# A change to a kernel

A Trainium2 kernel in raw Bass. Each change is traced through the code before it is run; then its result is given, and at the end why.

## The inputs

From the reference program:

~~~python
D_MODEL = 1024
BATCH = 1
SEQ = 1024
DEPTH = 1
CTX_LEN = 256
GRID_W = 64
N_MIXERS = 3
ALPHA = (2 * DEPTH) ** 0.25
BETA = (8 * DEPTH) ** -0.25
LN_EPS = 1e-6
RMS_EPS = 1e-6
N_MOD = 6
FFN_HIDDEN = -(-8 * D_MODEL // (3 * 256)) * 256
POOL_WINDOWS = (2, 4, 8, 16)
N_POOL_GROUPS = len(POOL_WINDOWS)
POOL_GROUP_DIM = D_MODEL // N_POOL_GROUPS
HGRN_HEAD_DIM = 128
HGRN_HEADS = D_MODEL // HGRN_HEAD_DIM
HGRN_CHUNK = 64
NA_HEAD_DIM = 64
NA_HEADS = D_MODEL // NA_HEAD_DIM
NA_ROWS = 8
NA_COLS = 16
NA_QBLOCK = 16
NA_KBAND = 32
N_POOL_LAYERS = len(range(0, DEPTH, N_MIXERS))
N_HGRN_LAYERS = len(range(1, DEPTH, N_MIXERS))
N_NA_LAYERS = len(range(2, DEPTH, N_MIXERS))
DEPTH_2 = 2
EPS = 1e-6
DA_HEADS = 8
DA_QK_DIM = 64
DA_V_DIM = 2 * DA_QK_DIM
DA_WIDTH = DA_HEADS * DA_V_DIM
Q_BLOCK = 128
ML_HEADS = 4
ML_QK_DIM = 128
ML_V_DIM = 256
ML_WIDTH = ML_HEADS * ML_V_DIM
ML_CHUNK = 128
CONV_WIDTH = 4
SG_GROUPS = 8
SG_CHUNK = 128
SG_WIDTH = 2 * D_MODEL
def setup_inputs(seed=0):
    out = dict(first_inputs(seed))
    for name, value in second_inputs(seed + 1).items():
        if name != "x":
            out[name + "_2"] = value
    return out
def setup_inputs(seed=0):
    import zlib
    import numpy as np
    out = dict(_drawn_inputs(seed))
    spreads = {}
    factors = {'pool_scale': 8.0,
     'l0_b_igate_2': 64.0,
     'l0_conv_b_2': 4.337,
     'l0_lambda_k2_2': 7.049,
     'l1_sg_norm_g_2': 3.525}
    for name, (base, spread) in spreads.items():
        noise = np.random.default_rng([zlib.crc32(name.encode()), seed]).standard_normal(out[name].shape)
        drawn = base * np.exp(spread * noise) if base else spread * noise
        out[name] = __import__('jax').numpy.asarray(drawn.astype(out[name].dtype))
    for name, factor in factors.items():
        out[name] = (out[name] * factor).astype(out[name].dtype)
    return out
~~~

## The kernel

This version passes the check below. Parts that the changes do not touch are left out, as marked.

~~~python
import math
from contextlib import ExitStack
import numpy as np
import concourse.bass as bass
from concourse import mybir
F32 = mybir.dt.float32
F32R = mybir.dt.float32r
BF16 = mybir.dt.bfloat16
ALU = mybir.AluOpType
ACT = mybir.ActivationFunctionType
AX_X = mybir.AxisListType.X
P = 128
T = 1024
HALF = 512
QUARTER = 256
D = 1024
KT = D // P
F_TILES = 2816 // P
N_MOD = 6
DA_HEADS, DA_QK, DA_V = 8, 64, 128
# ... lines 21 to 26 left out
ALPHA = 2.0 ** 0.25
# ... lines 28 to 41 left out
IN_ML = IN_DA + 4 * DA_HEADS
# ... lines 43 to 46 left out
C_GATES = F_TILES - 2
# ... lines 48 to 54 left out
OUT_DA = F_TILES
OUT_ML = OUT_DA + DA_HEADS
OUT_SG = OUT_ML + 2 * ML_HEADS
NORM_AT = 24640
GATE_STEPS = 4 + 3 * NC
LAST_ON_POOL = KT + 5
# ... lines 61 to 69 stand in the diff
    return (1, 0) if step in (5, 7) else (0, 1)
def half_of(e):
    return slice(e * HALF, (e + 1) * HALF)
def da_blocks(tile, e, odd):
    return tile[:, half_of(e)].rearrange("p (a s q) -> p a s q", s=2, q=P)[:, :, odd, :]
def turned_slots(i, part):
    lo, hi = 4 * part, min(4 * part + 4, i + 1)
    return slice(2 * lo + (i + 1) % 2, 2 * hi - i % 2, 2), hi - lo
# ... lines 78 to 87 left out
    return LATE_SQUARES.index((norm, n)) if norm in (3, 4) else n
def pair_event(t, late):
    return 2 * t + 1 if not late else t if t < 2 * KT else 2 * t - (2 * KT - 1)
class Beat:
    def __init__(self, sem, per=1, prime=0, first=0, base=0):
        self.sem, self.per, self.prime, self.first, self.base = sem, per, prime, first, base
    def at(self, turn, event=None):
        event = self.per - 1 if event is None else event
        return (turn - self.first) * self.per + (self.base + self.prime * self.per + event + 1)
def build(nc, x_t, params, mod_w, pool_w, w_in, w_c, edges, w_spatial, b_spatial, out):
    with ExitStack() as ctx:
        base = (nc.sbuf_base + 63) // 64 * 64
# ... lines 100 to 108 left out
        all_hi = fixed("slab_hi", [P, 3, KT, P], F32R)
        all_lo = fixed("slab_lo", [P, 3, KT, P], F32R)
# ... lines 111 to 116 left out
        h_hi = fixed("h_hi", [P, KT, T], F32R)
        h_lo = fixed("h_lo", [P, KT, T], F32R)
# ... lines 119 to 133 left out
        res_b0 = fixed("res_b0", [P, KT])
# ... lines 135 to 149 left out
        resid = fixed("resid", [P, KT, T])
# ... lines 151 to 172 left out
        TP = T + 2 * PAD
# ... lines 174 to 183 left out
        ffn_p1, ffn_p5, ffn_g = (take(f"ffn_{n}", [P, HALF])[0] for n in ("p1", "p5", "g"))
        ffn_u, o_u = take("ffn_u", [P, HALF])
        ffn_c = take("ffn_c", [P, HALF])[0]
        ffn_0 = take("ffn_0", [P, T], at=o_u)[0]
        ffn_s1, ffn_s2, ffn_s4 = (take(f"ffn_s{n}", [P, HALF])[0] for n in (1, 2, 4))
        ffn_hi0, o_h0 = take("ffn_hi0", [P, T], F32R)
        ffn_lo0 = take("ffn_lo0", [P, T], F32R)[0]
        t4_raw = take("t4_raw", [P, KT // 2, HALF], at=o_h0)[0]
# ... lines 192 to 195 left out
        (t1_hi, o_t1), (t1_lo, o_t1l) = (take(f"t1_{n}", [P, KT // 2, HALF], F32R) for n in ("hi", "lo"))
        (t2_hi, _), (t2_lo, o_t2l) = (take(f"t2_{n}", [P, KT // 2, HALF], F32R) for n in ("hi", "lo"))
        t1_raw, t2_raw = (take(f"t{n}_raw", [P, KT // 2, HALF], at=o)[0] for n, o in ((1, o_t1l), (2, o_t2l)))
        ffn_hi1, ffn_lo1 = (take(f"ffn_{n}1", [P, T], F32R, at=o_t1 + 4 * T * i)[0] for i, n in enumerate(("hi", "lo")))
        ffn_hi, ffn_lo = (ffn_hi0, ffn_hi1), (ffn_lo0, ffn_lo1)
        ffn_half = (ffn_c, ffn_p5)
        def first_input(n):
            e, k = divmod(n, KT)
            if e == 0:
                return (t1_raw if k < KT // 2 else t4_raw)[:, k % (KT // 2), :]
# ... lines 206 to 213 stand in the diff
            return {A11: raw[0][:, lo], S1: ffn_s1[:], A12: raw[0][:, hi], S3: raw[1][:, lo], S4: ffn_s4[:], S2: ffn_s2[:],
                    A22: raw[1][:, hi], OUT_0: raw[C][:, lo], OUT_1: raw[C][:, hi]}[j]
        take = overlay(acc_base)
        g_i, g_f, g_a, g_cum, g_u, g_max, g_d = (
# ... lines 218 to 264 left out
        ps = ctx.enter_context(nc.psum_tensor("ps", [P, 4 * T], F32))
        PS = [ps[:, n * T:(n + 1) * T] for n in range(4)]
# ... lines 267 to 271 left out
        BANK = [ps[:, n * HALF:(n + 1) * HALF] for n in range(8)]
# ... lines 273 to 282 left out
        def beat(name, per=1, prime=0, first=0):
            return Beat(ctx.enter_context(nc.semaphore(name)), per, prime, first)
        def after(earlier, total, per=1):
            return Beat(earlier.sem, per, base=total)
        in_load = [beat(f"in_load{s}", 16) for s in range(2)]
        c_load = beat("c_load", 16)
# ... lines 289 to 292 left out
        out_ev = beat("out_ev", 2 * KT, 1)
# ... lines 294 to 307 left out
        s_lo = [beat(f"s_lo{b}", KT) for b in range(2)]
        post_h = [beat(f"post_h{b}", KT) for b in range(2)]
        n_fuse = beat("n_fuse", 6)
        n_res, n_gain = beat("n_res", KT), beat("n_gain", 2 * KT)
# ... lines 312 to 322 stand in the diff
        a_vtr, a_vh, a_vl = beat("a_vtr", 2), beat("a_vh", 2), beat("a_vl", 2)
        a_score, a_max, a_exp = beat("a_score", 16), beat("a_max", 16), beat("a_exp", 16)
        a_rec, a_nr, a_p0, a_mix = beat("a_rec", 8), beat("a_nr", 8), beat("a_p0", 8), beat("a_mix", 8)
        a_tr, a_hi_d, a_lo_d = beat("a_tr", 12), beat("a_hi_d", 12), beat("a_lo_d", 12)
        a_pv, a_o, a_sq, a_r = beat("a_pv", 2), beat("a_o", 4), beat("a_sq", 4), beat("a_r", 2)
# ... lines 328 to 337 stand in the diff
        m_den, m_rd, m_hm = beat("m_den", 1 + 2 * NC), beat("m_rd", NC), beat("m_hm", NC)
        m_ot, m_otr, m_so, m_g = beat("m_ot", 2), beat("m_otr", 2), beat("m_so", 2), beat("m_g")
        m_ss, m_std, m_r, m_n = beat("m_ss", 8), beat("m_std"), beat("m_r"), beat("m_n", 8)
        m_ntr, m_z, m_y, m_yh, m_yl = beat("m_ntr", 2), beat("m_z", 2), beat("m_y", 2), beat("m_yh", 2), beat("m_yl", 2)
# ... lines 342 to 345 left out
        w_s, w_h, w_l = beat("w_s", 1, 1), beat("w_h", 1, 1), beat("w_l", 1, 1)
# ... lines 347 to 349 left out
        block = ctx.enter_context(nc.Block())
        @block.sync
        def _(sp):
            def load_in(n, slot, row=None):
                sp.wait_ge(in_split.sem, in_split.at(n - 2))
                sp.dma_start(raw[slot][:], w_in[bass.ds(n if row is None else row, 1)].rearrange("a p t -> p (a t)"))\
                  .then_inc(in_load[slot].sem, 16)
            def load_c(n, source, row):
                sp.wait_ge(c_split.sem, c_split.at(n - 1))
                sp.dma_start(raw[C][:], source[bass.ds(row, 1)].rearrange("a p t -> p (a t)"))\
                  .then_inc(c_load.sem, 16)
            sp.dma_start(par[:], params).then_inc(par_ld.sem, 16)
            for n in range(MOD_BLOCKS):
                if n >= MOD_BUFFERS:
                    sp.wait_ge(mod_mm.sem, mod_mm.at(n - MOD_BUFFERS))
                if n in X_BEFORE:
                    half = X_BEFORE.index(n)
                    tiles = slice(half * KT // 2, (half + 1) * KT // 2)
                    sp.dma_start(resid[:, tiles, :], x_t[:, tiles, :]).then_inc(x_ld[half].sem, 16)
                sp.dma_start(mod_big[n % MOD_BUFFERS][:], mod_w[MOD_ORDER[n]]).then_inc(mod_ld[n % MOD_BUFFERS].sem, 16)
            for s in range(2):
                sp.dma_start(raw[s][:], w_in[s]).then_inc(in_load[s].sem, 16)
# ... lines 372 to 389 stand in the diff
            sp.wait_ge(r_lo.sem, r_lo.at(LAST_F, A22))
            load_in(IN_FFN_OUT + 1, 1)
            load_c(C_GATES, w_c, C_GATES)
            for s in range(8):
                load_in(IN_DA + s, s % 2)
            with sp.Fori(1, DA_HEADS - 1) as h:
# ... lines 396 to 403 left out
            def load_head(h, last=False):
                n, row = IN_ML + 8 * h + 2, IN_ML + 10 * h + 2
# ... lines 406 to 423 left out
            def load_set(g, last=False):
                for n in range(3 if last else 4):
                    sp.wait_ge(in_split.sem, in_split.at(T_SV + 4 * g + (n - 3)))
# ... lines 427 to 429 left out
            sp.wait_ge(c_split.sem, c_split.at(TC_SV - 1))
# ... lines 431 to 452 left out
            for e in range(2):
                for k in range(KT):
                    n = e * KT + k
                    done, turn = (post_h[1], n) if n < LAST_ON_POOL else (post_h[0], n - LAST_ON_POOL)
# ... lines 457 to 460 left out
        def _(pool):
# ... lines 462 to 481 left out
            def split(n, slot, load, load_value, hi_done, used, done, fused=None):
                pool.wait_ge(load.sem, load_value)
                pool.wait_ge(used.sem, used.at(n - used.prime))
                hi = whi[slot][:].rearrange("p k f -> p (k f)")
# ... lines 486 to 495 left out
            def split_low(use, ns=range(1, 2 * KT, 2)):
                for n in ns:
                    e, k = divmod(n, KT)
                    pool.wait_ge(s_hi.sem, s_hi.at(use, n))
                    pool.tensor_tensor(h_lo[:, k, half_of(e)], input_tile(use, n), h_hi[:, k, half_of(e)].bitcast(F32),
                                       ALU.subtract).then_inc(s_lo[n % 2].sem, 1)
            def residual(use, ns=range(1, 2 * KT, 2)):
                for n in ns:
# ... lines 504 to 506 left out
                    pool.tensor_tensor(tile, tile, acc[:, k, half_of(e)], ALU.add).then_inc(post_h[1].sem, 1)
# ... lines 508 to 520 left out
            def low_part(hi_done, done, turn, low, src, high):
                pool.wait_ge(hi_done.sem, hi_done.at(turn))
                pool.tensor_tensor(low[:], src[:], high[:].bitcast(F32), ALU.subtract).then_inc(done.sem, 1)
            def weight_sums(f):
                for load in in_load:
                    pool.wait_ge(load.sem, load.at(f))
                a21 = block_source(S3)
                pool.tensor_tensor(ffn_s1[:], a21, block_source(A22), ALU.add).then_inc(r_sum.sem, 1)
                pool.wait_ge(r_sum.sem, r_sum.at(f, 0))
                pool.tensor_tensor(a21, block_source(A11), a21, ALU.subtract).then_inc(r_sum.sem, 1)
                pool.tensor_tensor(ffn_s2[:], ffn_s1[:], block_source(A11), ALU.subtract).then_inc(r_sum.sem, 1)
# ... lines 532 to 540 stand in the diff
                pool.tensor_tensor(ffn_c[:], ffn_c[:], ffn_g[:], ALU.mult).then_inc(f_mul.sem, 1)
                pool.wait_ge(f_silu.sem, f_silu.at(f, 1))
                pool.tensor_tensor(ffn_p5[:], ffn_p5[:], ffn_p1[:], ALU.mult).then_inc(f_mul.sem, 1)
            def hidden_low(f, dst):
                for e in range(2):
                    pool.wait_ge(f_hi.sem, f_hi.at(f, e))
                    pool.tensor_tensor(ffn_lo[dst][:, half_of(e)], ffn_half[e][:], ffn_hi[dst][:, half_of(e)].bitcast(F32),
                                       ALU.subtract).then_inc(f_lo.sem, 1)
            def input_difference(k):
# ... lines 550 to 585 stand in the diff
            for j in (A11, S1, A12, S3):
                block_low(LAST_F, 0, j)
            hidden_product(LAST_F - 1)
            for j in (S4, S2):
                block_low(LAST_F, 0, j)
            hidden_low(LAST_F - 1, 0)
            block_low(LAST_F, 0, A22)
            for s in range(2):
                pool.wait_ge(r_mm.sem, r_mm.at(LAST_F, (S3, S2)[s]))
                split_in(IN_FFN_OUT + s, s, IN_FFN_OUT // 2)
            hidden_product(LAST_F)
            hidden_low(LAST_F, 1)
            def gate_exponents():
                pool.wait_ge(g_dve.sem, GATE_STEPS)
                by_chunk = lambda col: col.to_broadcast([ML_HEADS, NC, CHUNK])
                pool.tensor_tensor(g_d[:], g_max[:], by_chunk(g_m[:, 0:NC].unsqueeze(2)), ALU.subtract).then_inc(g_exp.sem, 1)
                pool.tensor_tensor(g_d2[:], g_cum[:], g_max[:], ALU.add).then_inc(g_exp.sem, 1)
                pool.tensor_tensor(g_d3[:], g_u[:], by_chunk(g_max[:, :, CHUNK - 1:CHUNK]), ALU.subtract).then_inc(g_exp.sem, 1)
            pool.wait_ge(r_mm.sem, r_mm.at(LAST_F))
# ... lines 605 to 695 left out
        def _(pe):
            pe.sem_inc(in_mm.sem, in_mm.prime)
            pe.sem_inc(c_mm.sem, c_mm.prime)
            def three(dst, w_h, w_l, r_h, r_l, first, last):
                pe.matmul(dst, w_h, r_h, start=first, stop=False, skip_group_check=True)
                pe.matmul(dst, w_h, r_l, start=False, stop=False, skip_group_check=True)
                return pe.matmul(dst, w_l, r_h, start=False, stop=last, skip_group_check=True)
# ... lines 703 to 809 left out
            def mod_block(n):
# ... lines 811 to 813 left out
                for k in range(KT):
                    row = k % 4 * 32
# ... lines 816 to 881 left out
            def first_squares(k):
                if k in (1, 2, 3, 5):
                    square_part(0, 1, 4 + (1, 2, 3, 5).index(k))
# ... lines 885 to 888 left out
            FFN_BANK = {A11: BANK[4], S1: BANK[6], A12: BANK[4], S3: BANK[7], S4: BANK[6], S2: BANK[5], A22: BANK[7]}
            FFN_INPUT = {A11: (h_hi[:, low_k, 0:HALF], h_lo[:, low_k, 0:HALF]), A12: (h_hi[:, high_k, 0:HALF], h_lo[:, high_k, 0:HALF]),
                         S4: (h_hi[:, high_k, HALF:T], h_lo[:, high_k, HALF:T]), A22: (h_hi[:, low_k, HALF:T], h_lo[:, low_k, HALF:T]),
# ... lines 892 to 899 stand in the diff
                        pe.wait_ge(ready[0].sem, ready[0].at(ready[1] + k))
# ... lines 901 to 942 stand in the diff
                    ffn_in(2 * j + (1 + b), b)
                    ffn_out(2 * j + (1 + b), b)
            ffn_in(LAST_F, 0)
            slabs = [(b, ffn_hi[b], ffn_lo[b]) for b in range(2)]
            pe.wait_ge(f_silu.sem, f_silu.at(LAST_F, 0))
            pe.wait_ge(f_u.sem, f_u.at(LAST_F))
            pe.wait_ge(f_c.sem, f_c.at(LAST_F, 2))
            for b in range(2):
                pe.wait_ge(in_split.sem, in_split.at(IN_FFN_OUT + b))
                pe.wait_ge(f_lo.sem, f_lo.at(F_TILES - 2 + b))
                out_pass(F_TILES - 2, 0, b * KT, slabs[b:b + 1], True, nothing)
            def ffn_means(d):
                if d < 2:
                    for k in range(4 * d, 4 * d + 4):
                        pe.wait_ge(out_ev.sem, out_ev.at(F_TILES - 2, KT + k))
# ... lines 958 to 960 left out
                if d >= 3:
                    pe.wait_ge(out_ev.sem, out_ev.at(F_TILES - 1, 2 * (d - 3) + 1))
# ... lines 963 to 966 left out
            for k in range(5, KT):
                pe.wait_ge(out_ev.sem, out_ev.at(F_TILES - 1, 2 * k + 1))
# ... lines 969 to 1008 left out
            def da_scores(h, i):
# ... lines 1010 to 1020 left out
                for t0 in range(0, (i + 1) * P, HALF):
                    t1 = min(t0 + HALF, (i + 1) * P)
                    diagonal = t1 == (i + 1) * P
                    for n, (q, k) in enumerate(((q_hi, k_hi), (q_hi, k_lo), (q_lo, k_hi))):
                        for c in range(2):
                            rows = slice(c * DA_QK, (c + 1) * DA_QK)
# ... lines 1027 to 1069 left out
            def da_head(h, first=False, last=False):
# ... lines 1071 to 1110 left out
                for i in range(4, KT):
# ... lines 1112 to 1125 left out
                    if not last and i >= 5:
                        before = (a_ql, a_ql, a_kl)[i - 5]
# ... lines 1128 to 1386 left out
        def _(act):
# ... lines 1388 to 1448 left out
            def mean_out(norm, e):
                act.wait_ge(n_mean_mm.sem, n_mean_mm.at(norm, e))
                act.activation(mean_q[e][:], stat_bank[norm][e], ACT.Copy, scale=1.0 / D).then_inc(n_mean.sem, 1)
# ... lines 1452 to 1455 left out
            def root_shifted(e):
                act.wait_ge(n_fuse.sem, n_fuse.at(0, 3 * e + 2))
                act.activation(std_q[e][:], mean_q[e][:], ACT.Sqrt, bias=shift_mean[:, 0:1], scale=1.0 / D).then_inc(n_std.sem, 1)
            def shift(n):
# ... lines 1460 to 1462 left out
                act.activation(tile, tile, ACT.Identity, bias=par_col("ln_b1", k)).then_inc(n_out.sem, 1)
            def square_sum(norm, n, event):
                e, k = divmod(n, KT)
                act.wait_ge(out_ev.sem, event)
# ... lines 1467 to 1471 left out
            def save_residual(e):
                act.dma_start(res_scr[:, :, half_of(e)], resid[:, :, half_of(e)]).then_inc(spill.sem, 16)
            def split_high(use, n):
                e, k = divmod(n, KT)
                act.wait_ge(s_tmp.sem, s_tmp.at(use, n))
                act.activation(h_hi[:, k, half_of(e)], input_tile(use, n), ACT.Copy).then_inc(s_hi.sem, 1)
# ... lines 1478 to 1486 left out
                square_centred(0, n)
            mod_read(11)
            square_centred(0, KT + 2)
# ... lines 1490 to 1504 stand in the diff
                    act.wait_ge(f_om.sem, f_om.at(f - 2, (KT - 1, 2 * KT - 1)[j - S4]))
                block_high(f, b, j)
            for n in range(2 * KT):
                e, k = divmod(n, KT)
# ... lines 1509 to 1515 stand in the diff
                split_high(0, n)
            def turned_high(done, value, dst, src):
                act.wait_ge(done.sem, value)
                act.activation(dst, src, ACT.Copy).then_inc(t_hi.sem, 1)
            def copy_first(f, first=False):
                act.wait_ge(r_mm.sem, r_mm.at(f, A11))
                if not first:
                    act.wait_ge(f_mul.sem, f_mul.at(f - 1))
                act.activation(ffn_p1[:], BANK[4], ACT.Copy).then_inc(f_pc.sem, 1)
            def copy_fifth(f, first=False):
                act.wait_ge(r_mm.sem, r_mm.at(f, S1))
                if not first:
                    act.wait_ge(f_lo.sem, f_lo.at(f - 1))
                act.activation(ffn_p5[:], BANK[6], ACT.Copy).then_inc(f_pc.sem, 1)
            def gate_first(f):
                act.wait_ge(r_mm.sem, r_mm.at(f, A12))
                act.activation(ffn_g[:], BANK[4], ACT.Silu).then_inc(f_silu.sem, 1)
            def gate_second(f):
                act.wait_ge(f_c.sem, f_c.at(f, 0))
                act.activation(ffn_p1[:], ffn_p1[:], ACT.Silu).then_inc(f_silu.sem, 1)
            def hidden_high(f, dst):
                if dst == 0:
                    act.wait_ge(f_om.sem, f_om.at(f - 1))
                for e in range(2):
                    act.wait_ge(f_mul.sem, f_mul.at(f, e))
                    act.activation(ffn_hi[dst][:, half_of(e)], ffn_half[e][:], ACT.Copy).then_inc(f_hi.sem, 1)
# ... lines 1542 to 1570 stand in the diff
                hidden_high(f - 1, 0)
                ring_high(f, b, S2)
            def ffn(f, b):
                copy_first(f)
                ring_high(f, b, A22)
                copy_fifth(f)
                ring_high(f, b, OUT_0)
                gate_first(f)
                ring_high(f, b, OUT_1)
                ring_high(f + 1, 1 - b, A11)
                ring_high(f + 1, 1 - b, S1)
                gate_second(f)
# ... lines 1583 to 1585 left out
            with act.Fori(1, F_TILES // 2 - 1) as j:
# ... lines 1587 to 1945 left out
        def _(dve):
# ... lines 1947 to 1970 left out
            def window(k):
# ... lines 1972 to 1976 left out
                src, lo, hi = xpad[k % 3], 0, TP
                for n in range(levels):
                    back, ahead = (1, 0) if n == 0 else (2 ** (n - 1), 2 ** (n - 1))
                    lo, hi = lo + back, hi - ahead
# ... lines 1981 to 2051 left out
            def split_low(use, n):
                e, k = divmod(n, KT)
                dve.wait_ge(s_hi.sem, s_hi.at(use, n))
                dve.tensor_tensor(h_lo[:, k, half_of(e)], input_tile(use, n), h_hi[:, k, half_of(e)].bitcast(F32),
                                  ALU.subtract).then_inc(s_lo[0].sem, 1)
            def low_done(n):
                dve.wait_ge(s_lo[n % 2].sem, s_lo[n % 2].at(0, n // 2))
            def input_sums(k):
                low_done(KT + k)
                dve.wait_ge(t1_sum.sem, t1_sum.at(k))
                dve.wait_ge(s_tmp.sem, s_tmp.at(0, 3 * KT // 2 + k))
                third, second = first_input(KT + k), first_input(3 * KT // 2 + k)
                dve.tensor_tensor(third, second, third, ALU.subtract).then_inc(t_sum.sem, 1)
                low_done(3 * KT // 2 + k)
                dve.wait_ge(t_sum.sem, t_sum.at(2 * k))
                dve.tensor_tensor(second, second, first_input(k), ALU.subtract).then_inc(t_sum.sem, 1)
            def input_fourth(k):
                low_done(KT // 2 + k)
                dve.wait_ge(t_sum.sem, t_sum.at(2 * k + 1))
                dve.tensor_tensor(t4_raw[:, k, :], t4_raw[:, k, :], first_input(3 * KT // 2 + k), ALU.subtract).then_inc(t_sum.sem, 1)
            def turned_low(turn, dst, src, high):
                dve.wait_ge(t_hi.sem, t_hi.at(turn))
                dve.tensor_tensor(dst, src, high.bitcast(F32), ALU.subtract).then_inc(t_low.sem, 1)
# ... lines 2075 to 2081 left out
            for e in range(2):
                for k in range(KT):
                    gain(0, resid, k, e, "ln_g0", n_out)
                    if e == 0 and k in (1, 2, 4, 6):
                        center(0, KT + 4 + (1, 2, 4, 6).index(k))
                    if e == 0 and k == 5:
# ... lines 2088 to 2100 stand in the diff
                    for e in range(2):
                        add_half(PS[2 + d % 2], slab, o, d, e, gain, to, done, e)
            def add_half(src, slab, o, d, e, gain=None, to=acc, done=c_mm, n=0):
                cols = slice(e * HALF, (e + 1) * HALF)
# ... lines 2105 to 2107 left out
                    dve.wait_ge(done.sem, done.at(slab))
                if gain is not None:
                    ins = dve.scalar_tensor_tensor(to[:, d, cols], src[:, cols], gain[:, d:d + 1], to[:, d, cols], ALU.mult, ALU.add)
# ... lines 2111 to 2118 stand in the diff
                dve.tensor_tensor(ffn_p5[:], BANK[7], ffn_p5[:], ALU.add).then_inc(f_y.sem, 1)
            def ffn_hidden(f):
                dve.wait_ge(r_mm.sem, r_mm.at(f, S2))
                dve.wait_ge(f_lo.sem, f_lo.at(f - 1))
                dve.tensor_tensor(ffn_u[:], BANK[5], ffn_p1[:], ALU.add).then_inc(f_u.sem, 1)
                dve.wait_ge(f_u.sem, f_u.at(f))
                dve.tensor_tensor(ffn_p1[:], BANK[6], ffn_u[:], ALU.add).then_inc(f_c.sem, 1)
                dve.wait_ge(f_y.sem, f_y.at(f))
# ... lines 2127 to 2162 stand in the diff
                    ffn(2 * j + (1 + b))
            ffn_upper(LAST_F)
            ffn_hidden(LAST_F)
            def add_tile(o, e, t, late, slab=None, gain=None, to=acc, done=in_mm):
# ... lines 2167 to 2171 left out
                src, dst = BANK[4 + t % 4], to[:, d, half_of(e)]
                if gain is not None:
                    ins = dve.scalar_tensor_tensor(dst, src, gain[:, d:d + 1], dst, ALU.mult, ALU.add)
                else:
                    ins = dve.tensor_tensor(dst, src, dst, ALU.add)
                ins.then_inc(out_ev.sem, 1 if late and t < 2 * KT else 2)
            def ffn_add(e, t, slab=None):
                add_tile(F_TILES - 2, e, t, True, slab, g2, resid)
            dve.wait_ge(out_ev.sem, out_ev.at(F_TILES - 3))
# ... lines 2181 to 2190 left out
            def mean_square(e):
# ... lines 2192 to 2194 left out
                dve.scalar_tensor_tensor(mean_q[e][:], cross_bank[e], 2.0, mean_q[e][:], ALU.mult, ALU.add).then_inc(n_fuse.sem, 1)
# ... lines 2196 to 2629 left out
def kernel(**inputs):
# ... lines 2631 to 2660 left out
    ffn_in, w0, w1 = a["ffn_w_in"][0], a["l0_w_in_2"], a["l1_w_in_2"]
# ... lines 2662 to 2718 left out
~~~

## The check

Each version is built for the chip and then run in the instruction-level simulator with its race detector on. The run must end, and the outputs must be finite and agree with the reference within bounds. A version can fail by a data race, a semaphore race, a deadlock, NaN or inf, wrong values, a read of memory that it has not written, or a refusal by the build. The simulator fills memory that was never written with NaN and refuses most reads of bytes that still belong to an earlier tile. The race detector takes semaphore waits and drains, with what follows from them, as order. Queue order serves between TensorE's matmuls and transposes, except in the row-tile case below; on another engine it does not order a compute instruction's write after an earlier compute instruction's read, whatever the distance. It also counts as data races, when nothing orders them, two engines on one PSUM bank and 32-partition quadrant, reads included; two matmuls from different row tiles of one tiling mode into one bank and quadrant; and two Pool instructions in which different Q7 cores both read or both write the same 16 partitions, the cores being counted from each operand's start partition. A wait on an engine's compute instruction covers its earlier compute instructions. Most reads of SBUF or PSUM bytes last written under another tensor's name are refused, padding included.

## Change 1, to the kernel above

~~~diff
--- before.py
+++ after.py
@@ -61,9 +61,17 @@
 N_RING, N_BLOCKS, N_PROD = 6, 9, 7
 A11, S1, A12, S3, S4, S2, A22, OUT_0, OUT_1 = range(N_BLOCKS)
 LAST_F = F_TILES - 1
+FIRST_ORDER = (A11, S3, A12, A22, OUT_0, OUT_1)
+FIRST_SKIP = N_BLOCKS - len(FIRST_ORDER)
 FIRST_PAIR = IN_FFN_OUT - 2
-def ring_slot(b, j):
-    return (N_BLOCKS * b + j + 4) % N_RING
+def is_first(f):
+    return isinstance(f, int) and f == 1
+def block_event(f, j):
+    return FIRST_ORDER.index(j) + FIRST_SKIP if is_first(f) else j
+def first_event(j):
+    return j + FIRST_SKIP
+def ring_slot(f, b, j):
+    return ((FIRST_ORDER.index(j) if is_first(f) else N_BLOCKS * b + j) + 4) % N_RING
 DA_TILES = {3: (0, 1), 4: (2, 3), 5: (4, 5), 6: (6,), 7: (7,)}
 def da_halves(d):
     step = next(i for i in DA_TILES if d in DA_TILES[i])
@@ -206,8 +214,8 @@
             return (t3_raw if k < KT // 2 else t2_raw)[:, k % (KT // 2), :]
         def input_tile(use, n):
             return first_input(n) if use == 0 else tmp[n % 4][:]
-        def ring(tile, b, j):
-            q = ring_slot(b, j)
+        def ring(tile, f, b, j):
+            q = ring_slot(f, b, j)
             return tile[:, q // 2, q % 2 * (KT // 2):(q % 2 + 1) * (KT // 2), :]
         def block_source(j):
             lo, hi = slice(0, HALF), slice(HALF, T)
@@ -312,11 +320,12 @@
         spill, refill, acc_zero = beat("spill", 32), beat("refill", 16), beat("acc_zero")
         store = beat("store", 16)
         f_silu, f_mul, f_hi, f_lo = beat("f_silu", 2), beat("f_mul", 2), beat("f_hi", 2), beat("f_lo", 2)
-        r_hi, r_lo, r_sum, r_mm = (beat(f"r_{n}", per, first=1) for n, per in (("hi", N_BLOCKS), ("lo", N_BLOCKS), ("sum", 4), ("mm", N_PROD)))
-        f_om, f_pc, f_y = beat("f_om", 2 * KT), beat("f_pc", 2, first=1), beat("f_y", first=1)
-        f_u, f_c = beat("f_u", first=1), beat("f_c", 3, first=1)
+        r_hi, r_lo = (Beat(ctx.enter_context(nc.semaphore(f"r_{n}")), N_BLOCKS, first=1, base=-FIRST_SKIP) for n in ("hi", "lo"))
+        r_mm = Beat(ctx.enter_context(nc.semaphore("r_mm")), N_PROD, first=1, base=-FIRST_SKIP)
+        r_sum, f_om, f_pc, f_y = beat("r_sum", 4, first=2), beat("f_om", 2 * KT), beat("f_pc", 2, first=2), beat("f_y", first=2)
+        f_u, f_c = beat("f_u", first=2), beat("f_c", 3, first=2)
         t1_sum, t_sum, t_hi, t_low, t3_low = beat("t1_sum"), beat("t_sum"), beat("t_hi"), beat("t_low"), beat("t3_low")
-        RING_ALL = N_BLOCKS * LAST_F - 2
+        RING_ALL = N_BLOCKS * LAST_F - 2 - FIRST_SKIP
         g_in, g_act, g_dve, g_exp, g_st = beat("g_in"), beat("g_act"), beat("g_dve"), beat("g_exp"), beat("g_st", 16)
         in_half = beat("in_half")
         a_qh, a_ql, a_kh, a_kl, a_v, a_z = (beat(f"a_{n}", 2) for n in ("qh", "ql", "kh", "kl", "v", "z"))
@@ -328,10 +337,10 @@
         a_ss, a_std = beat("a_ss"), beat("a_std")
         a_y, a_yh, a_yl = beat("a_y", 2), beat("a_yh", 2), beat("a_yl", 2)
         m_ld = beat("m_ld", 80)
-        m_conv, m_silu, m_q = after(r_hi, RING_ALL, 8), after(r_lo, RING_ALL, 2), after(r_sum, 4 * LAST_F)
-        m_qkh, m_qkl, m_vt = after(r_mm, N_PROD * LAST_F, 3), after(f_om, 2 * KT * (F_TILES - 2), 3), after(f_pc, 2 * LAST_F, 2)
-        m_vh, m_vl = after(f_y, LAST_F, 2), after(f_u, LAST_F, 5)
-        m_ktr, m_kw, m_kwh, m_kwl = after(f_c, 3 * LAST_F), after(t1_sum, 4, 8), after(t_sum, 12), after(t_hi, 16)
+        m_conv, m_silu, m_q = after(r_hi, RING_ALL, 8), after(r_lo, RING_ALL, 2), after(r_sum, 4 * (LAST_F - 1))
+        m_qkh, m_qkl, m_vt = after(r_mm, N_PROD * LAST_F - FIRST_SKIP, 3), after(f_om, 2 * KT * (F_TILES - 2), 3), after(f_pc, 2 * (LAST_F - 1), 2)
+        m_vh, m_vl = after(f_y, LAST_F - 1, 2), after(f_u, LAST_F - 1, 5)
+        m_ktr, m_kw, m_kwh, m_kwl = after(f_c, 3 * (LAST_F - 1)), after(t1_sum, 4, 8), after(t_sum, 12), after(t_hi, 16)
         m_vtr, m_dt, m_de, m_mask = after(t_low, 12, 2), after(t3_low, 4, 8), beat("m_de"), beat("m_mask")
         m_s, m_am, m_ah, m_al = beat("m_s"), beat("m_am"), beat("m_ah"), beat("m_al")
         m_p, m_c, m_ch, m_cl, m_num = beat("m_p", 7), beat("m_c", 7), beat("m_ch", 7), beat("m_cl", 7), beat("m_num", 8)
@@ -372,18 +381,21 @@
             def load_ring(f, slot, source, row, done):
                 sp.dma_start(raw[slot][:], source[bass.ds(row, 1)].rearrange("a p t -> p (a t)")).then_inc(done.sem, 16)
             def load_pair(f):
-                sp.wait_ge(r_lo.sem, r_lo.at(f - 1, A12))
+                sp.wait_ge(r_lo.sem, r_lo.at(f - 1, block_event(f - 1, A12)))
                 load_ring(f, 0, w_in, 2 * f, in_load[0])
-                sp.wait_ge(r_lo.sem, r_lo.at(f - 1, A22))
+                sp.wait_ge(r_lo.sem, r_lo.at(f - 1, block_event(f - 1, A22)))
                 load_ring(f, 1, w_in, 2 * f + 1, in_load[1])
             for s in range(2):
                 sp.wait_ge(in_split.sem, in_split.at(FIRST_PAIR + s))
                 load_ring(1, s, w_in, 2 + s, in_load[s])
             load_ring(1, C, w_c, 0, c_load)
-            with sp.Fori(2, LAST_F) as f:
+            def load_turn(f):
                 load_pair(f)
-                sp.wait_ge(r_lo.sem, r_lo.at(f - 1, OUT_1))
+                sp.wait_ge(r_lo.sem, r_lo.at(f - 1, block_event(f - 1, OUT_1)))
                 load_ring(f, C, w_c, f - 1, c_load)
+            load_turn(2)
+            with sp.Fori(3, LAST_F) as f:
+                load_turn(f)
             load_pair(LAST_F)
             sp.wait_ge(r_lo.sem, r_lo.at(LAST_F, A12))
             load_in(IN_FFN_OUT, 0)
@@ -532,9 +544,9 @@
                 pool.wait_ge(r_sum.sem, r_sum.at(f, 2))
                 pool.tensor_tensor(ffn_s4[:], block_source(A12), ffn_s2[:], ALU.subtract).then_inc(r_sum.sem, 1)
             def block_low(f, b, j):
-                pool.wait_ge(r_hi.sem, r_hi.at(f, j))
-                pool.tensor_tensor(ring(all_lo, b, j).rearrange("p k f -> p (k f)"), block_source(j),
-                                   ring(all_hi, b, j).rearrange("p k f -> p (k f)").bitcast(F32), ALU.subtract).then_inc(r_lo.sem, 1)
+                pool.wait_ge(r_hi.sem, r_hi.at(f, block_event(f, j)))
+                pool.tensor_tensor(ring(all_lo, f, b, j).rearrange("p k f -> p (k f)"), block_source(j),
+                                   ring(all_hi, f, b, j).rearrange("p k f -> p (k f)").bitcast(F32), ALU.subtract).then_inc(r_lo.sem, 1)
             def hidden_product(f):
                 pool.wait_ge(f_c.sem, f_c.at(f, 2))
                 pool.wait_ge(f_silu.sem, f_silu.at(f, 0))
@@ -550,36 +562,36 @@
                 pool.wait_ge(s_tmp.sem, s_tmp.at(0, KT + k))
                 pool.wait_ge(s_lo[k % 2].sem, s_lo[k % 2].at(0, k // 2))
                 pool.tensor_tensor(first_input(k), first_input(KT + k), first_input(k), ALU.subtract).then_inc(t1_sum.sem, 1)
-            weight_sums(1)
-            for j in (A11, S1):
+            for j in (A11, S3):
                 block_low(1, 0, j)
             for k in range(2):
                 split_low(0, (KT + 2 * k + 1,))
                 input_difference(2 * k)
                 input_difference(2 * k + 1)
             split_low(0, (2 * KT - 3, 2 * KT - 1))
-            block_low(1, 0, A12)
+            for j in (A12, A22):
+                block_low(1, 0, j)
             for k in range(KT // 2):
                 pool.wait_ge(t_hi.sem, t_hi.at(KT // 2 + k))
                 pool.tensor_tensor(t3_lo[:, k, :], t3_raw[:, k, :], t3_hi[:, k, :].bitcast(F32), ALU.subtract)\
                     .then_inc(t3_low.sem, 1)
-            for j in (S3, S4, S2, A22, OUT_0):
+            for j in (OUT_0, OUT_1):
                 block_low(1, 0, j)
             pool.wait_ge(f_hi.sem, f_hi.at(0))
             pool.tensor_tensor(ffn_lo0[:], ffn_0[:], ffn_hi0[:].bitcast(F32), ALU.subtract).then_inc(f_lo.sem, 2)
-            block_low(1, 0, OUT_1)
             weight_sums(2)
-            def ring_turn(f, b):
+            def ring_turn(f, b, product=True):
                 for j in (A11, S1, A12, S3):
                     block_low(f, b, j)
-                hidden_product(f - 1)
+                if product:
+                    hidden_product(f - 1)
                 for j in (S4, S2):
                     block_low(f, b, j)
                 hidden_low(f - 1, 0)
                 for j in (A22, OUT_0, OUT_1):
                     block_low(f, b, j)
                 weight_sums(f + 1)
-            ring_turn(2, 1)
+            ring_turn(2, 1, product=False)
             with pool.Fori(1, F_TILES // 2 - 1) as j:
                 for b in range(2):
                     ring_turn(2 * j + (1 + b), b)
@@ -892,8 +904,8 @@
                          S1: (t1_hi, t1_lo), S2: (t2_hi, t2_lo), S3: (t3_hi, t3_lo)}
             FFN_OPENS = (A11, S1, S3, S2)
             def ffn_product(f, b, j, ready=None):
-                pe.wait_ge(r_lo.sem, r_lo.at(f, j))
-                w_h, w_l = ring(all_hi, b, j), ring(all_lo, b, j)
+                pe.wait_ge(r_lo.sem, r_lo.at(f, block_event(f, j)))
+                w_h, w_l = ring(all_hi, f, b, j), ring(all_lo, f, b, j)
                 r_h, r_l = FFN_INPUT[j]
                 for k in range(KT // 2):
                     if ready is not None:
@@ -901,42 +913,59 @@
                     mm = three(FFN_BANK[j], w_h[:, k, :], w_l[:, k, :], r_h[:, k, :], r_l[:, k, :],
                                k == 0 and j in FFN_OPENS, k == KT // 2 - 1)
                 mm.then_inc(r_mm.sem, 1)
+            FIRST_PRODUCTS = ((A11, 0, 1, 5), (S3, 0, 1, 7), (A11, 0, 0, 4), (S3, 0, 0, 6),
+                              (A12, 1, 1, 5), (A12, 1, 0, 4), (A22, 1, 1, 7), (A22, 1, 0, 6))
+            def ffn_regular():
+                for i, (j, rows, e, bank) in enumerate(FIRST_PRODUCTS):
+                    pe.wait_ge(r_lo.sem, r_lo.at(1, block_event(1, j)))
+                    w_h, w_l = ring(all_hi, 1, 0, j), ring(all_lo, 1, 0, j)
+                    for k in range(KT // 2):
+                        row = rows * (KT // 2) + k
+                        mm = three(BANK[bank], w_h[:, k, :], w_l[:, k, :], h_hi[:, row, half_of(e)], h_lo[:, row, half_of(e)],
+                                   rows == 0 and k == 0, rows == 1 and k == KT // 2 - 1)
+                    if i % 2 == 1:
+                        mm.then_inc(r_mm.sem, 1)
             def ffn_in(f, b, first=False):
-                if not first:
-                    pe.wait_ge(f_silu.sem, f_silu.at(f - 1, 0))
+                pe.wait_ge(f_silu.sem, f_silu.at(f - 1, 0))
                 ffn_product(f, b, A11)
-                if not first:
+                if first:
+                    pe.wait_ge(f_mul.sem, f_mul.at(1, 0))
+                else:
                     pe.wait_ge(f_c.sem, f_c.at(f - 1, 0))
-                ffn_product(f, b, S1, (t_low, 0) if first else None)
+                ffn_product(f, b, S1, (t_low, 4) if first else None)
                 pe.wait_ge(f_pc.sem, f_pc.at(f, 0))
                 ffn_product(f, b, A12)
-                if not first:
+                if first:
+                    pe.wait_ge(f_mul.sem, f_mul.at(1, 1))
+                else:
                     pe.wait_ge(f_c.sem, f_c.at(f - 1, 2))
                 ffn_product(f, b, S3, (t3_low, 0) if first else None)
                 pe.wait_ge(f_pc.sem, f_pc.at(f, 1))
                 ffn_product(f, b, S4)
-                if not first:
+                if first:
+                    pe.wait_ge(f_silu.sem, f_silu.at(1, 1))
+                else:
                     pe.wait_ge(f_u.sem, f_u.at(f - 1))
-                ffn_product(f, b, S2, (t_low, 4) if first else None)
+                ffn_product(f, b, S2, (t_low, 8) if first else None)
                 pe.wait_ge(f_y.sem, f_y.at(f))
-                ffn_product(f, b, A22, (t_low, 8) if first else None)
+                ffn_product(f, b, A22, (t_low, 0) if first else None)
             def ffn_out(f, b):
                 o = f - 1
                 pe.wait_ge(f_lo.sem, f_lo.at(o))
                 for d in range(KT):
                     j = (OUT_0, OUT_1)[d // 4]
                     if d % 4 == 0:
-                        pe.wait_ge(r_lo.sem, r_lo.at(f, j))
+                        pe.wait_ge(r_lo.sem, r_lo.at(f, block_event(f, j)))
                     for e in range(2):
                         if d >= 2:
                             pe.wait_ge(out_ev.sem, out_ev.at(o, 2 * (d - 2) + e))
                         else:
                             pe.wait_ge(out_ev.sem, out_ev.at(o - 1, 2 * (KT - 2 + d) + e))
-                        three(PS[d % 2][:, half_of(e)], ring(all_hi, b, j)[:, d % 4, :], ring(all_lo, b, j)[:, d % 4, :],
+                        three(PS[d % 2][:, half_of(e)], ring(all_hi, f, b, j)[:, d % 4, :], ring(all_lo, f, b, j)[:, d % 4, :],
                               ffn_hi0[:, half_of(e)], ffn_lo0[:, half_of(e)], True, True).then_inc(f_om.sem, 1)
-            ffn_in(1, 0, first=True)
+            ffn_regular()
             ffn_out(1, 0)
-            ffn_in(2, 1)
+            ffn_in(2, 1, first=True)
             ffn_out(2, 1)
             with pe.Fori(1, F_TILES // 2 - 1) as j:
                 for b in range(2):
@@ -1490,15 +1519,21 @@
             act.wait_ge(mod_col.sem, 6)
             RING_SUM = {S1: 0, S3: 1, S2: 2, S4: 3}
             def block_high(f, b, j):
-                if j in RING_SUM:
+                if j in RING_SUM and not is_first(f):
                     act.wait_ge(r_sum.sem, r_sum.at(f, RING_SUM[j]))
                 else:
-                    load, turn = {A11: (in_load[0], f), A12: (in_load[0], f), A22: (in_load[1], f)}.get(j, (c_load, f - 1))
+                    load, turn = {A11: (in_load[0], f), A12: (in_load[0], f), A22: (in_load[1], f), S3: (in_load[1], f)}.get(j, (c_load, f - 1))
                     act.wait_ge(load.sem, load.at(turn))
-                act.activation(ring(all_hi, b, j).rearrange("p k f -> p (k f)"), block_source(j), ACT.Copy).then_inc(r_hi.sem, 1)
+                act.activation(ring(all_hi, f, b, j).rearrange("p k f -> p (k f)"), block_source(j), ACT.Copy).then_inc(r_hi.sem, 1)
             def ring_high(f, b, j):
                 if j >= A22:
                     act.wait_ge(r_mm.sem, r_mm.at(f, j - A22))
+                elif isinstance(f, int) and is_first(f - 1):
+                    before = FIRST_ORDER[(j + 3) % N_RING]
+                    if before < OUT_0:
+                        act.wait_ge(r_mm.sem, r_mm.at(1, first_event({A11: 1, S3: 1, A12: 2, A22: 3}[before])))
+                    else:
+                        act.wait_ge(f_om.sem, f_om.at(0, KT * (before - OUT_0) + KT - 1))
                 elif j < S4:
                     act.wait_ge(r_mm.sem, r_mm.at(f - 1, j + 3))
                 else:
@@ -1509,7 +1544,7 @@
                 if n == KT:
                     block_high(1, 0, A11)
                     root(0, 1)
-                    block_high(1, 0, S1)
+                    block_high(1, 0, S3)
                 act.wait_ge(n_out.sem, n_out.at(0, n))
                 act.activation(first_input(n), resid[:, k, half_of(e)], ACT.Identity, scale=sc2p[:, k:k + 1],
                                bias=ffn_b0[:, k:k + 1]).then_inc(s_tmp.sem, 1)
@@ -1542,29 +1577,30 @@
             for k in range(KT // 2):
                 turned_high(t1_sum, t1_sum.at(k), t1_hi[:, k, :], t1_raw[:, k, :])
             act.wait_ge(in_mm.sem, in_mm.at(FIRST_PAIR + 1))
-            block_high(1, 0, A12)
+            for j in (A12, A22):
+                block_high(1, 0, j)
+            act.activation(ffn_0[:], PS[0], ACT.Silu).then_inc(f_silu.sem, 2)
             for k in range(KT // 2):
                 turned_high(t_sum, t_sum.at(2 * k), t3_hi[:, k, :], t3_raw[:, k, :])
-            block_high(1, 0, S3)
-            copy_first(1, first=True)
+            for j in (OUT_0, OUT_1):
+                block_high(1, 0, j)
+            act.wait_ge(r_mm.sem, r_mm.at(1, first_event(0)))
+            for k in range(KT // 2):
+                turned_high(t_sum, t_sum.at(KT + k), h_hi[:, k, HALF:T], t4_raw[:, k, :])
+            act.wait_ge(f_mul.sem, f_mul.at(0))
+            act.wait_ge(t_low.sem, t_low.at(KT // 2 - 1))
+            act.activation(ffn_hi0[:], ffn_0[:], ACT.Copy).then_inc(f_hi.sem, 2)
+            act.wait_ge(r_mm.sem, r_mm.at(1, first_event(2)))
+            act.activation(ffn_g[:], BANK[4], ACT.Silu).then_inc(f_silu.sem, 1)
+            act.activation(ffn_p1[:], BANK[5], ACT.Silu).then_inc(f_silu.sem, 1)
+            def residual_in(k):
+                act.activation(resid[:, k, :], resid[:, k, :], ACT.Identity, scale=ALPHA, bias=res_b0[:, k:k + 1]).then_inc(n_res.sem, 1)
+            for k in range(KT):
+                residual_in(k)
             for k in range(KT // 2):
                 turned_high(t_sum, t_sum.at(2 * k + 1), t2_hi[:, k, :], t2_raw[:, k, :])
-            copy_fifth(1, first=True)
-            block_high(1, 0, S4)
-            block_high(1, 0, S2)
-            for k in range(KT // 2):
-                turned_high(t_sum, t_sum.at(KT + k), h_hi[:, k, HALF:T], t4_raw[:, k, :])
-            ring_high(1, 0, A22)
-            act.activation(ffn_0[:], PS[0], ACT.Silu).then_inc(f_silu.sem, 2)
-            gate_first(1)
-            ring_high(1, 0, OUT_0)
-            act.wait_ge(f_mul.sem, f_mul.at(0))
-            act.wait_ge(t_low.sem, t_low.at(3 * KT // 2 - 1))
-            act.activation(ffn_hi0[:], ffn_0[:], ACT.Copy).then_inc(f_hi.sem, 2)
-            ring_high(1, 0, OUT_1)
             ring_high(2, 1, A11)
             ring_high(2, 1, S1)
-            gate_second(1)
             def ring_rest(f, b):
                 for j in (A12, S3, S4):
                     ring_high(f, b, j)
@@ -2088,13 +2124,11 @@
                         dve.wait_ge(mod_turn.sem, mod_turn.at(10))
                     if k % 2 == 1:
                         split_low(0, e * KT + k - 1)
-                    if e == 1 and k >= 5 and k % 2 == 1:
-                        input_sums((k - 5) // 2)
                 if e == 0:
                     reciprocal(0, 1)
                     modulation_part(11, G2)
-            input_sums(2)
-            input_sums(3)
+            for k in range(KT // 2):
+                input_sums(k)
             def add_out(slab, o, gain=None, to=acc, done=c_mm):
                 dve.wait_ge(out_ev.sem, out_ev.at(o - 1))
                 for d in range(KT):
@@ -2111,8 +2145,6 @@
                 else:
                     ins = dve.tensor_tensor(to[:, d, cols], src[:, cols], to[:, d, cols], ALU.add)
                 ins.then_inc(out_ev.sem, 1)
-            def residual_in(k):
-                dve.tensor_scalar(resid[:, k, :], resid[:, k, :], ALPHA, res_b0[:, k:k + 1], ALU.mult, ALU.add).then_inc(n_res.sem, 1)
             def ffn_upper(f):
                 dve.wait_ge(r_mm.sem, r_mm.at(f, S3))
                 dve.wait_ge(f_pc.sem, f_pc.at(f, 1))
@@ -2127,36 +2159,38 @@
                 dve.tensor_tensor(ffn_p5[:], ffn_p5[:], ffn_u[:], ALU.add).then_inc(f_c.sem, 1)
                 dve.wait_ge(r_mm.sem, r_mm.at(f, A22))
                 dve.tensor_tensor(ffn_c[:], BANK[7], ffn_u[:], ALU.add).then_inc(f_c.sem, 1)
-            def ffn_add_out(o):
-                for d in range(KT):
-                    for e in range(2):
-                        dve.wait_ge(f_om.sem, f_om.at(o, 2 * d + e))
-                        dst = resid[:, d, half_of(e)]
-                        dve.scalar_tensor_tensor(dst, PS[d % 2][:, half_of(e)], g2[:, d:d + 1], dst, ALU.mult, ALU.add)\
-                           .then_inc(out_ev.sem, 1)
+            def ffn_add_tile(o, d):
+                for e in range(2):
+                    dve.wait_ge(f_om.sem, f_om.at(o, 2 * d + e))
+                    dst = resid[:, d, half_of(e)]
+                    dve.scalar_tensor_tensor(dst, PS[d % 2][:, half_of(e)], g2[:, d:d + 1], dst, ALU.mult, ALU.add)\
+                       .then_inc(out_ev.sem, 1)
             g2 = mod[:, G2]
             half_k = range(KT // 2)
             for k in half_k:
-                turned_low(k, t1_lo[:, k, :], t1_raw[:, k, :], t1_hi[:, k, :])
-            for k in half_k:
                 input_fourth(k)
-            for k in half_k:
-                turned_low(KT + k, t2_lo[:, k, :], t2_raw[:, k, :], t2_hi[:, k, :])
             dve.wait_ge(s_tmp.sem, s_tmp.at(0))
             for k in half_k:
-                turned_low(3 * KT // 2 + k, h_lo[:, k, HALF:T], t4_raw[:, k, :], h_hi[:, k, HALF:T])
-            ffn_upper(1)
+                turned_low(KT + k, h_lo[:, k, HALF:T], t4_raw[:, k, :], h_hi[:, k, HALF:T])
             dve.wait_ge(f_silu.sem, f_silu.at(0))
             dve.tensor_tensor(ffn_0[:], PS[1], ffn_0[:], ALU.mult).then_inc(f_mul.sem, 2)
-            for k in range(KT):
-                residual_in(k)
-            ffn_hidden(1)
-            dve.wait_ge(n_res.sem, n_res.at(0))
-            ffn_add_out(0)
+            for k in half_k:
+                turned_low(k, t1_lo[:, k, :], t1_raw[:, k, :], t1_hi[:, k, :])
+            dve.wait_ge(r_mm.sem, r_mm.at(1, first_event(3)))
+            dve.wait_ge(f_lo.sem, f_lo.at(0))
+            dve.wait_ge(f_silu.sem, f_silu.at(1))
+            dve.tensor_tensor(ffn_c[:], BANK[6], ffn_g[:], ALU.mult).then_inc(f_mul.sem, 1)
+            dve.tensor_tensor(ffn_p5[:], BANK[7], ffn_p1[:], ALU.mult).then_inc(f_mul.sem, 1)
+            for d in range(KT):
+                dve.wait_ge(n_res.sem, n_res.at(0, d))
+                ffn_add_tile(0, d)
+            for k in half_k:
+                turned_low(3 * KT // 2 + k, t2_lo[:, k, :], t2_raw[:, k, :], t2_hi[:, k, :])
             def ffn(f):
                 ffn_upper(f)
                 ffn_hidden(f)
-                ffn_add_out(f - 1)
+                for d in range(KT):
+                    ffn_add_tile(f - 1, d)
             ffn(2)
             with dve.Fori(1, F_TILES // 2 - 1) as j:
                 for b in range(2):
~~~

### Trace

1. Hunks in order.
- Constants: `FIRST_ORDER`, `FIRST_SKIP` = 3, `block_event`, and `ring_slot` with f.
- `ring` takes f.
- Beats `r_hi`, `r_lo`, `r_mm` get base -3; `r_sum`, `f_pc`, `f_y`, `f_u`, `f_c` start at 2; `RING_ALL` and the `m_*` bases change.
- SP: turn 2 is peeled from the loop.
- Pool: first-turn sums and hidden product are removed; lows reordered.
- PE: `ffn_regular` on banks 4 to 7; turn 2 takes the `first` waits.
- ACT: first-turn highs reordered, h_hi overwritten with t4, two Silus, `residual_in` moved here.
- DVE: `input_sums` later, lows reordered, two multiplies, adds per tile.

2. Totals. `r_hi.at(1, 3)` = -3+3+1 = 1 and `r_hi.at(2, 0)` = 9-3+1 = 7; turn 1 makes six highs. Turns 1 to 20 give 6 + 19*9 = 177 and turn 21 gives 7, so 184; `RING_ALL` = 189-2-3 = 184. `r_mm`: 4 + 20*7 = 144 = 147-3. `r_sum` runs for turns 2 to 21, 80 = 4*20. `f_pc` 40, `f_y` 20, `f_u` 20, `f_c` 60 agree. `t_hi` still makes 16 and `t_low` 12.

3. Slots. Turn 1: A11 4, S3 5, A12 0, A22 1, OUT_0 2, OUT_1 3. Turn 2 (b=1) is (13+j)%6: A11 1, S1 2, A12 3, S3 4, S4 5, S2 0, A22 1. `before = FIRST_ORDER[(j + 3) % N_RING]` gives A22, OUT_0, OUT_1, A11, S3, A12, matching each slot. Is each waited for after its last read? `r_mm` rises after products i = 1, 3, 5, 7. A11 and S3 end by i=3 (event 1), A12 by i=5 (event 2), A22 at i=7 (event 3). OUT_0 waits `f_om` 8, OUT_1 waits 16. For turn 3, f-1 is 2, so `is_first` is false and A11 (slot 4) waits `r_mm.at(2, 3)`, the S3 that held slot 4. A middle trip has a register f and the old formulas.

4. Turn 1 slots 0 to 3 hold the turn-0 weights until their matmuls end; ACT waits `in_mm.at(FIRST_PAIR + 1)` before A12. Slots 4 and 5 are written at n == KT, the same two slots at the same place as before.

5. SP. `load_pair(2)` waits `r_lo` 3 (A11, S3, A12 lows), then 4 (A22), and `load_turn` waits 6. raw[0] is read by A11 and A12, raw[1] by S3 and A22. Could A12's wait release raw[0] early? It is third in Pool's order, and each low waited for its ACT high. The S3 high waits `in_load[1].at(1)` = 32, the second load. Nothing changes `block_source(S3)` before `weight_sums(2)`, which waits 48, so turn 1 reads plain A21.

6. Arithmetic of `ffn_regular`. Bank 4 = A11*low + A12*high at e=0, bank 5 the same at e=1; banks 6 and 7 are the A21/A22 sums. Each bank has one start (rows 0, k 0), so by the Trainium skill's PSUM page `first_mm` clears only its own bank and the later products accumulate. Results: ffn_c = bank 6 * silu(bank 4), ffn_p5 = bank 7 * silu(bank 5), as `ffn_half` expects.

7. Can banks 5 and 7, now opened earlier, still have earlier readers? Turn 0's products need all of h, hence the last even `s_lo` from DVE and odd from Pool, which follow `modulation_part(11, G2)` and ACT's reads. Ordered.

8. Bank reuse in turn 2. A11 into bank 4 waits `f_silu.at(1,0)` = 3. S1 into bank 6 waits `f_mul` 3, after the DVE read. S3 into 7 waits `f_mul` 4. S2 into 5 waits `f_silu` 4, after ACT read bank 5. S4 waits `f_pc`, A22 waits `f_y`. ACT reads 4 and 5 after `r_mm` 3 while PE is on 7 and 6: different banks.

9. Does writing t4 into h_hi[low, HALF:T] destroy input still needed? Only i=0 and i=1 (rows 0, e=1) read it in turn 1; ACT waits `r_mm.at(1, first_event(0))` = 1, posted by i=1. DVE writes h_lo after `t_hi.at(KT + k)`. Turn 2's A11 reads columns 0:HALF; its A22 waits `t_low` 1 to 4, S1 5 to 8, S2 9 to 12, in DVE's order t4, t1, t2. ACT's order is t1, t3, t4, t2; DVE's indices 0, 8, 12 and Pool's 4 fit.

10. Aliases. t4_raw lies under ffn_hi0/ffn_lo0: ACT waits `t_low.at(KT // 2 - 1)` = 4, so DVE's four reads are over and, through `t_hi`, ACT's own. t1_lo overwrites t1_raw: DVE's reads in `input_sums` are covered by `t_sum.at(2 * k + 1)` in `input_fourth`. t2_lo follows `t_hi` 13 to 16, which ACT posts after waiting `t_sum` 12. ffn_0 spans ffn_u and ffn_c: before writing ffn_c, DVE waits `f_lo.at(0)`, hence Pool's read and ACT's before it.

11. The moved `residual_in`: ACT earlier read resid for `first_input`, and queue order does not cover a write after a read. DVE's `input_sums(3)` waits `s_tmp` 16 and then raises `t_sum`; ACT waited `t_sum` 12. That also covers DVE's gain writes, and Pool through `low_done(15)`. The writer of res_b0 is not printed; earlier DVE, ACT or Pool writes reach ACT by the same chain. Scale immediate with [P,1] bias is a legal activation. DVE waits `n_res.at(0, d)` before each add.

12. Remaining reuse. `copy_first(2)` waits `f_mul` 4, so DVE has read ffn_p1 and ffn_g. `copy_fifth(2)` waits `f_lo` 4, after Pool's read of ffn_p5. `hidden_high(1, 0)` waits `f_om` 16 and `f_mul` 3, 4. Pool's first `f_mul` increment follows `f_c(2,2)` from DVE, so the change of incrementing engine is ordered.

13. Is there a cycle? PE's A11/S3 need Pool's first two lows. ACT then goes A12, A22, Silu, t3, OUT highs, `r_mm` 1, t4. A12/A22 lows come after Pool's h lows, which turn 0 needs. Pool's t3 needs only `t_hi` 8, then OUT lows. DVE t4 lows, ffn_0 multiply, ffn_hi0, ffn_lo0 and `ffn_out(1, 0)` follow. DVE's adds need `f_silu` 4 and `n_res`, which ACT issues before its `f_om` wait in `ring_high(2, 1, S1)`. `residual_in` waits for nothing, and DVE's t2 lows come after the adds while ACT's t2 highs need only `t_sum`. No cycle.

14. New multiplies take one PSUM input each and write SBUF; GpSimd gets no PSUM operand. No tensor is added, so space is unchanged.

15. Weighing: no fault was found. The riskiest access is the overwrite of h_hi[low, HALF:T] while turn 1 still multiplies, closed by `act.wait_ge(r_mm.sem, r_mm.at(1, first_event(0)))` with the e=1 products issued first. What remains is in unprinted lines, such as the placement of t3 buffers. The version is expected to pass.

Verdict before the run: it passes the check (chance of passing: 88 in 100).

### Result

The version passed the check. It also gave the right result on a Trainium2 chip.

## Why change 1 passed

A near version deadlocked:

~~~text
DeadlockException: Deadlock detected!
simulate(): machine quiescent with 9 timeline(s) still parked — deadlock:
  Core 0: PL waits for ACT, ACT waits for PL.
  The program has branches, so an instruction said to be still to come may never run.
  Core 0: PL is stuck at I-767 (EventSemaphore, just before kernel.py:581): f_hi (Sem160) is 0 and must be >= 2. ACT I-9497 (Activation, kernel.py:1592) would add 2, but comes 1 instruction after I-9496, where ACT is stuck; 10 more instructions would add to it.
[cut]
~~~

From that version to this one:

~~~diff
--- before.py
+++ after.py
@@ -2172,5 +2172,5 @@
             dve.wait_ge(s_tmp.sem, s_tmp.at(0))
             for k in half_k:
-                turned_low(3 * KT // 2 + k, h_lo[:, k, HALF:T], t4_raw[:, k, :], h_hi[:, k, HALF:T])
+                turned_low(KT + k, h_lo[:, k, HALF:T], t4_raw[:, k, :], h_hi[:, k, HALF:T])
             dve.wait_ge(f_silu.sem, f_silu.at(0))
             dve.tensor_tensor(ffn_0[:], PS[1], ffn_0[:], ALU.mult).then_inc(f_mul.sem, 2)
@@ -2186,5 +2186,5 @@
                 ffn_add_tile(0, d)
             for k in half_k:
-                turned_low(KT + k, t2_lo[:, k, :], t2_raw[:, k, :], t2_hi[:, k, :])
+                turned_low(3 * KT // 2 + k, t2_lo[:, k, :], t2_raw[:, k, :], t2_hi[:, k, :])
             def ffn(f):
                 ffn_upper(f)
~~~

The change reorders ACT's first-turn copies to t1, t3, t4, t2, and every consumer of `t_hi` must count in that order. The easiest place to break was DVE's t4 lows. Their wait through `turned_low(KT + k, h_lo[:, k, HALF:T], ...)` is for `t_hi` 9 to 12. ACT posts exactly those with its t4 highs, before it waits `t_low.at(KT // 2 - 1)` = 4 and writes `ffn_hi0`.

The near version had `3 * KT // 2 + k` there, so the first t4 low waited for 13. ACT's thirteenth `t_hi` increment is the first t2 high, which it issues only after the `ffn_hi0` activation. That activation stands behind two waits: `f_mul.at(0)`, which only DVE's `ffn_0` multiply after the same loop can meet, and four `t_low` increments from the loop itself. The message shows the result. Pool waits for `f_hi` >= 2, which the `ffn_hi0` Activation would supply, one instruction after the place where ACT is stuck. The printed part does not name DVE or ACT's semaphore. In the code the `f_mul` wait comes before the `t_low` wait and neither can be met while DVE is stopped in its t4 loop; that ACT is parked on `f_mul` is inferred, and fits "ACT waits for PL", since Pool also increments `f_mul` later.

The rule comes from the code: a count on a semaphore that one engine's compute instructions raise, as ACT's activations raise `t_hi`, means that engine's issue order. The second differing line gives the t2 lows 13 to 16. With 9 to 12 they would not have waited for the t2 highs (not run apart from the deadlock).

The trace in hindsight. Steps 9 and 13 decide it: "DVE's indices 0, 8, 12 and Pool's 4 fit" covers the very indices the near version swapped, and step 13 walks the chain from t4 lows to `ffn_lo0`. Step 10 has the other half, `t_low` 4 before `ffn_hi0`. Recounted: `t_hi` t1 1 to 4, t3 5 to 8, t4 9 to 12, t2 13 to 16; `r_hi` 184; `r_mm` 144; all agree. Step 11 left the writer of `res_b0` open and step 15 the placement of the t3 buffers; step 7 leans partly on unprinted lines. The simulator pass settles these for the checker, and the correct chip result supports them there.

To carry over. When a change reorders the copies that feed one counting semaphore, renumber every consumer by the producer's new order. Then check that no consumer's count lies behind a producer wait which that consumer must itself release.
